# A change to a kernel

A Trainium2 kernel in raw Bass. Each change is traced through the code before it is run; then its result is given, and at the end why.

## The inputs

From the reference program:

~~~python
D_MODEL = 1024
BATCH = 1
SEQ = 256
DEPTH = 2
GRID_W = 64
CTX_LEN = 256
RET_HEADS = 4
RET_DK = 128
RET_DV = 256
RET_CHUNK = 128
RET_GAMMA_EXP0 = 5
NA_HEADS = 8
NA_DH = 64
NA_KH_MAX = 8
NA_KW = 16
FOU_GROUPS = 4
FOU_DG = 128
N_BRANCH = 3
D_FF = 2816
ROPE_BASE = 10000.0
LN_EPS = 1e-6
RET_QK_W = RET_HEADS * RET_DK
RET_V_W = RET_HEADS * RET_DV
NA_W = NA_HEADS * NA_DH
FOU_W = FOU_GROUPS * FOU_DG
SPLIT_SIZES = (RET_QK_W, RET_QK_W, RET_V_W, RET_V_W, NA_W, NA_W, NA_W, FOU_W, N_BRANCH * D_MODEL)
SPLIT_POINTS = tuple(sum(SPLIT_SIZES[:i + 1]) for i in range(len(SPLIT_SIZES) - 1))
D_IN = sum(SPLIT_SIZES)
DEEPNORM_ALPHA = (2 * DEPTH) ** 0.25
DEEPNORM_BETA = (8 * DEPTH) ** -0.25
kernel_name = 'hybrid_retention_natten_fnet_prefix_trunk'
~~~

The reference program's inputs, by name, type and shape:

~~~text
x: float32 [1, 256, 1024]
c: float32 [1, 1024]
ctx: float32 [1, 256, 1024]
c_ctx: float32 [1024]
ada_w: float32 [2, 1024, 9216]
ada_b: float32 [2, 9216]
ln_w: float32 [2, 3, 1024]
ln_b: float32 [2, 3, 1024]
ffa_w1: float32 [2, 1024, 2816]
ffa_w3: float32 [2, 1024, 2816]
ffa_w2: float32 [2, 2816, 1024]
mix_w_in: float32 [2, 1024, 8192]
ret_decay_logit: float32 [2, 2, 4]
ret_gn_w: float32 [2, 1024]
ret_gn_b: float32 [2, 1024]
ret_w_out: float32 [2, 1024, 1024]
na_rpb: float32 [2, 8, 15, 31]
na_w_out: float32 [2, 512, 1024]
fou_w_out: float32 [2, 512, 1024]
mix_w_o: float32 [2, 1024, 1024]
ffb_w1: float32 [2, 1024, 2816]
ffb_w3: float32 [2, 1024, 2816]
ffb_w2: float32 [2, 2816, 1024]
~~~

## The kernel

This version passes the check below. Parts that the changes do not touch are left out, as marked.

~~~python
import itertools
from contextlib import ExitStack
import concourse.bass as bass
from concourse import mybir
F32 = mybir.dt.float32
F32R = mybir.dt.float32r
ALU = mybir.AluOpType
ACT = mybir.ActivationFunctionType
AXX = mybir.AxisListType.X
P = 128
D = 1024
KD = D // P
SEQ = CTX = 256
TOK = SEQ + CTX
NT = TOK // P
LT = SEQ // P
DEPTH = 2
FF = 2816
KF = FF // P
GRID_W = 64
ROWS = SEQ // GRID_W
RH, DK, DV = 4, 128, 256
NH, DH = 8, 64
FG = 4
RPB_R, RPB_C = 15, 31
TAB = 128
EPS = 1e-6
ALPHA = float((2 * DEPTH) ** 0.25)
C_RQ, C_RK, C_RV, C_RG = 0, 512, 1024, 2048
C_NQ, C_NK, C_NV, C_FU, C_GT = 3072, 3584, 4096, 4608, 5120
RING = 4
TAIL = RING
UN = 1024
SUBS = 3 * DEPTH
AR = 2
HEAD = 7
# ... lines 37 to 42 stand in the diff
    return ([(p, 0, SEQ) for p in range(HEAD)] + [(p, 0, TOK) for p in range(HEAD, KF)] +
            [(p, SEQ, TOK) for p in range(HEAD)])
def ret_steps(l):
    first = [(r, 0, SEQ) for r in (*range(KD), *range(12, 16), *range(8, 12))]
    return first + [(r, SEQ, TOK) for r in ((*range(KD), *range(12, 16)) if l < DEPTH - 1 else ())] + [(r, SEQ, TOK) for r in range(8, 12)]
def ret_slots(l):
# ... lines 49 to 56 stand in the diff
    at, u = {}, 0
    def put(name, n):
        nonlocal u
        at[name] = u
        u += n
    put("first", N_FIRST)
    for l in range(DEPTH):
        two = 2 if l < DEPTH - 1 else 1
        put(("w13", 3 * l), 2 * len(ffn_steps(3 * l)))
        put(("w2", 3 * l), 2 * KF)
        put(("ret_in", l), len(ret_steps(l)))
# ... lines 68 to 76 left out
    return at
def trunk(nc, io, out):
    AT = plan()
    END = AT["end"]
    ctx = ExitStack()
    with ctx:
        def sem(name):
            return ctx.enter_context(nc.semaphore(name))
        def sb(name, shape, dt=F32, scope=ctx):
            return scope.enter_context(nc.sbuf_tensor(name, shape, dt))
        ps = ctx.enter_context(nc.psum_tensor("ps", [P, 8, 512], F32))
# ... lines 88 to 94 stand in the diff
        mean256 = sb("mean256", [P, P])
        gnw = sb("gnw", [P, DEPTH, KD])
        gnb = sb("gnb", [P, DEPTH, KD])
        lgt = sb("lgt", [P, DEPTH * 2 * RH])
        small = sb("small", [P, 6, DEPTH * 2 * RH])
        c2 = sb("c2", [P, 2, KD])
        st = sb("st", [P, 2, 2, 12])
        mv = sb("mv", [P, 2, NT, 4])
        vmean = sb("vmean", [P, 2, RH])
        rvs = sb("rvs", [P, 36, LT])
        rve, nhalf = rvs[:, 0:4], rvs[:, 4]
# ... lines 106 to 143 left out
        with Scope() as mix:
            rgz = sb("rgz", [P, KD, TOK], scope=mix)
            with Scope() as s:
                kq = sb("kq", [P, 8, TOK], scope=s)
# ... lines 148 to 150 left out
                rq2 = sb("rq2", [P, 2, 2, SEQ], scope=s)
# ... lines 152 to 169 left out
        tab = nc.dram_tensor("rpb_table", [DEPTH, NH, RPB_R, TAB], F32).ap()
        loaded = [sem(f"loaded{i}") for i in range(RING)]
        w_rounded, w_split, unit_done = sem("w_rounded"), sem("w_split"), sem("unit_done")
        c_in, ident_in, const_in, pad_zero, pad_in, tab_in, dist_in, dft_in, adab_in = [
            sem(n) for n in ("c_in", "ident_in", "const_in", "pad_zero", "pad_in", "tab_in", "dist_in", "dft_in", "adab_in")]
        x_in, ctx_in, tables_set, c_turned, c_sig, c_silu = [sem(n) for n in ("x_in", "ctx_in", "tables_set", "c_turned", "c_sig", "c_silu")]
        scale_copied, shift_turned, shift_taken, shift_ctx = [sem(n) for n in ("scale_copied", "shift_turned", "shift_taken", "shift_ctx")]
        lg_abs, lg_exp, lg_ready = sem("lg_abs"), sem("lg_exp"), sem("lg_ready")
        ada_loaded = [sem(f"ada_loaded{i}") for i in range(AR)]
        ada_step, adab_turned, adab_copied, adab_ready = [sem(n) for n in ("ada_step", "adab_turned", "adab_copied", "adab_ready")]
        gbias_in, first_mm, ada_mm, mod_taken, gate_ready, mods_ready = [sem(n) for n in ("gbias_in", "first_mm", "ada_mm", "mod_taken", "gate_ready", "mods_ready")]
        y_tile, ln_in, post_stat, post_rstd, x_ready = [sem(n) for n in ("y_tile", "ln_in", "post_stat", "post_rstd", "x_ready")]
        pre_stat, pre_rstd, pre_norm, h_turned, h_mod, h_hi, h_lo = [
            sem(n) for n in ("pre_stat", "pre_rstd", "pre_norm", "h_turned", "h_mod", "h_hi", "h_lo")]
        y_half, h_mod_vec, slot_free = sem("y_half"), sem("h_mod_vec"), sem("slot_free")
        ff_sig, ff_gate, ff_mul = sem("ff_sig"), sem("ff_gate"), sem("ff_mul")
# ... lines 186 to 192 stand in the diff
        f_one, f_onec, f_two, f_hi, f_lo = [sem(n) for n in ("f_one", "f_onec", "f_two", "f_hi", "f_lo")]
        bias_in = [sem(f"bias_in{i}") for i in range(4)]
        bias_masked, nq_zero, nv_zero, nq_copied = [sem(n) for n in ("bias_masked", "nq_zero", "nv_zero", "nq_copied")]
        n_score, n_max, n_exp, n_norm, n_turn, n_turnc, n_out, n_hi, n_lo = [
            sem(n) for n in ("n_score", "n_max", "n_exp", "n_norm", "n_turn", "n_turnc", "n_out", "n_hi", "n_lo")]
        o_hi, o_lo = sem("o_hi"), sem("o_lo")
        g_sig, g_sum = sem("g_sig"), sem("g_sum")
        dve_step, pool_step = sem("dve_step"), sem("pool_step")
        stored = sem("stored")
        def tiles(i):
            return NT if i < SUBS - 2 else LT
# ... lines 204 to 239 left out
        def slots(i):
# ... lines 241 to 244 left out
        def in_banks(i):
            return [h_bank(i, t) + j for t in range(LT) for j in range(2)]
# ... lines 247 to 255 left out
        def half_step(i, p, half):
            if i == SUBS - 1 or p >= HEAD:
                return p
            return p if half == 0 else KF + p
        def stage0(i):
            return sum((KF if j % 3 != 1 else KD) * (2 if both(j) else 1) for j in range(i))
        RET = [len(ret_steps(l)) for l in range(DEPTH)]
        in0 = [0, RET[0] + 8]
        X_UNITS = 16
        r_items = [[(h, s) for h in range(RH) for s in range(2 if l < DEPTH - 1 else 1)] for l in range(DEPTH)]
        n_items = [[(2 * pr + a, s, q) for pr in range(NH // 2) for s in range(2 if l < DEPTH - 1 else 1) for q in range(LT) for a in range(2)]
                   for l in range(DEPTH)]
        f_items = [[(gr, s) for gr in range(FG) for s in range(2 if l < DEPTH - 1 else 1)] for l in range(DEPTH)]
# ... lines 269 to 275 stand in the diff
        def streams(i):
            return 2 if tiles(i) == NT else 1
        def early(l):
            return 2 // (len(r_items[l]) // RH)
        def key_n(item):
            return TOK if item[1] == 0 else CTX
        def chunks(i):
            if i < 0:
                return [(0, 0)]
            return [(i, 2)] + ([(i + 1, 0), (i + 1, 1)] if i + 1 < SUBS else [])
        def ada0(i):
            return KD * sum(len(chunks(j)) for j in range(-1, i))
# ... lines 288 to 298 left out
        ada_ops = list(itertools.accumulate((chunk_streams(s, w) for i in range(-1, SUBS) for s, w in chunks(i) for _ in range(KD)),
                                            initial=0))
        def load_bias(queue, l, h):
            for r in range(ROWS):
                row = (l * NH + h) * RPB_R + 7 - r
                src = bass.AP(tab.tensor, offset=row * TAB, ap=[[1, GRID_W], [TAB, ROWS], [1, GRID_W]])
                part = (r % 2) * GRID_W
                queue.dma_start(bias[part:part + GRID_W, h % 4, r // 2, :].rearrange("p (r c) -> p r c", r=ROWS), src)\
# ... lines 307 to 309 left out
        def _(sp):
            def unit(u, src):
                if u >= N_FIRST + RING:
                    sp.wait_ge(w_split, u - RING + 1)
                elif u >= RING:
                    sp.wait_ge(unit_done, u - RING + 1)
                s = u % RING
                k = src.shape[1]
                sp.dma_start(raw[:, s, :].rearrange("p (k n) -> p k n", k=k), src).then_inc(loaded[s], 16)
            def ada_load(i, n):
                s, w = chunks(i)[n // KD]
                kt, m = n % KD, ada0(i) + n
                if m >= AR:
                    sp.wait_ge(ada_step, ada_ops[m - AR + 1])
                sp.dma_start(araw[:, m % AR, :], io["ada_w"][s // 3, kt * P:(kt + 1) * P, bass.ds((s % 3 * 3 + w) * D, D)])\
                  .then_inc(ada_loaded[m % AR], 16)
            def gate_bias(i):
                if i:
                    sp.wait_ge(gate_ready, gate_halves(i))
                c = (i % 3 * 3 + 2) * D
                sp.dma_start(gbias[:], io["ada_b"][i // 3, c:c + D].partition_broadcast(P)).then_inc(gbias_in, 16)
            def rows(w, c0, n, k0=0, k1=KD):
                return w[k0 * P:k1 * P, bass.ds(c0, n)].rearrange("(k p) n -> p k n", p=P)
            sp.dma_start(crow[:, 0], io["c"].rearrange("a (k p) -> (a k) p", p=P)).then_inc(c_in, 16)
            sp.dma_start(crow[:, 1], io["c_ctx"].rearrange("(k p) -> k p", p=P)).then_inc(c_in, 16)
            for u in range(N_FIRST):
                ada_load(-1, u)
                unit(u, io["ada_w"][0, u * P:(u + 1) * P, D:2 * D].rearrange("(k p) n -> p k n", p=P))
            def ln_params(i):
                if i % 3 == 1:
                    sp.wait_ge(unit_done, AT["wo", i // 3])
                    sp.wait_ge(g_sum, 5 + 40 * (i // 3 + 1))
                elif i >= 1:
                    sp.wait_ge(x_ready, post0(i))
                sp.dma_start(lnw[:], io["ln_w"][i // 3, i % 3].partition_broadcast(P)).then_inc(ln_in, 16)
                sp.dma_start(lnb[:], io["ln_b"][i // 3, i % 3].partition_broadcast(P)).then_inc(ln_in, 16)
            def ffn(i):
# ... lines 347 to 352 left out
                for q, (p, lo, hi) in enumerate(ffn_steps(i)):
                    unit(u + 2 * q, rows(w1, p * P, P))
                    upto = min(n_ada, sum(pace[:max(q - 4, 0)]) + AR)
                    for n in range(issued, upto):
                        ada_load(i, n)
                    issued = upto
                    unit(u + 2 * q + 1, rows(w3, p * P, P))
                    if i == 0 and q == 2:
                        for t in range(LT):
                            sp.dma_start(x[:, LT + t, :], io["ctx"][0, t * P:(t + 1) * P, :]).then_inc(ctx_in, 16)
                    if q == 4:
                        gate_bias(i)
                assert issued == n_ada
                ln_params(i)
                u = AT["w2", i]
# ... lines 368 to 379 stand in the diff
                for j in range(4):
                    unit(AT["fu", l] + j, rows(win, C_FU + j * P, P))
                gate_bias(i)
                u = AT["na_in", l]
                for n in range(AR):
                    ada_load(i, n)
                for gi, c0 in enumerate((C_NK, C_NQ)):
                    for j in range(4):
                        unit(u + 4 * gi + j, rows(win, c0 + j * P, P))
                for j in range(4):
                    unit(AT["nv", l] + j, rows(win, C_NV, 512, 2 * j, 2 * j + 2))
                    if j:
                        ada_load(i, AR + j - 1)
                for n in range(AR + 3, MERGE_ADA):
                    ada_load(i, n)
                for h in range(4, NH):
                    sp.wait_ge(n_max, n0[l] + len(n_items[l]) // 4 * (h // 2 - 2) + 3 + h % 2)
                    load_bias(sp, l, h)
                u = AT["merge", l]
                for mm in range(KD):
                    c = mm * P
                    v = u + 5 * mm
                    unit(v, rows(win, c + C_GT, P))
                    unit(v + 1, rows(io["ret_w_out"][l], c, P))
                    unit(v + 2, rows(win, c + (C_GT + D), P))
                    unit(v + 3, rows(io["na_fou_w_out"][l], c, P))
                    for n in range(MERGE_LOADS[l][mm]):
                        ada_load(i, MERGE_ADA + sum(MERGE_LOADS[l][:mm]) + n)
                    unit(v + 4, rows(win, c + (C_GT + 2 * D), P))
                for q in range(KD):
                    unit(AT["wo", l] + q, rows(io["mix_w_o"][l], 0, D, q, q + 1))
# ... lines 411 to 415 left out
            sp.wait_ge(x_ready, post0(SUBS - 1) + 1)
            sp.dma_start(out[0, 0:P, :], x[:, 0, :]).then_inc(stored, 16)
            for h in range(2):
                sp.wait_ge(x_ready, post0(SUBS - 1) + 2 + h)
                sp.dma_start(out[0, P:2 * P, h * 512:(h + 1) * 512], x[:, 1, h * 512:(h + 1) * 512]).then_inc(stored, 16)
            sp.wait_ge(stored, 16 * 3)
        @block.scalar
        def _(act):
# ... lines 424 to 456 left out
            def stage(i, u, src, n, q):
                sh_ = (stage_m if i % 3 == 1 else stage_f)[0]
                half, k0 = divmod(q, n)
# ... lines 460 to 465 left out
                else:
                    act.wait_ge(ff_mul, 2 + ff0(i) + half_step(i, k0, half) + 1)
                A.activation(sh_[:, q % slots(i)], src[:, k0, half * SEQ:(half + 1) * SEQ], ACT.Copy).then_inc(stage_hi, 1)
            def down(i, u, src, n):
                for q in range(TAIL, n * (2 if both(i) else 1)):
                    if n == KF or q < n:
                        rounded(u + q)
                    stage(i, u, src, n, q)
# ... lines 474 to 513 left out
            def ffn(i):
                u, m = AT["w13", i], ff0(i)
                B, steps = in_banks(i), ffn_steps(i)
                for q, (p, lo, hi) in enumerate(steps):
                    v, j = u + 2 * q, q % 2
                    if htiles(i) == NT and q in (3, 5):
                        normalise(i, 2 + q // 4)
                    if q >= len(steps) - TAIL:
                        stage(i, AT["w2", i], g, KF, q - (len(steps) - TAIL))
                    rounded(v + 4)
                    act.wait_ge(unit_done, v + 1)
                    act.wait_ge(ff_mul, m + q + 1)
                    A.activation(sgf[:, j, lo:hi], ps[:, B[2 * j], lo:hi], ACT.Sigmoid).then_inc(ff_sig, 1)
                    if htiles(i) == NT and q in (3, 5):
                        modulate(i, 2 + q // 4)
                    if i == 0:
                        tables(q)
# ... lines 531 to 538 stand in the diff
                    act.dma_start(gnw[:, l, :], io["ret_gn_w"][l].rearrange("(k p) -> p k", p=P), allow_slow_non_contiguous=True).then_inc(const_in, 16)
                    act.dma_start(gnb[:, l, :], io["ret_gn_b"][l].rearrange("(k p) -> p k", p=P), allow_slow_non_contiguous=True).then_inc(const_in, 16)
                elif q == HEAD + 4 + DEPTH:
                    act.dma_start(lgt[:], io["ret_decay_logit"].rearrange("l d h -> (l d h)").partition_broadcast(P)).then_inc(const_in, 16)
                    act.wait_ge(pad_in, 16 * DEPTH)
                    for l in range(DEPTH):
                        act.dma_start(tab[l].rearrange("h r c -> (h r) c"), pad[:, l, :]).then_inc(tab_in, 16)
                elif q == HEAD + 7 + DEPTH:
                    act.wait_ge(tab_in, 16 * DEPTH)
                    act.wait_ge(const_in, 16 * N_CONST)
                    A.activation(small[:, 0], lgt[:], ACT.Abs).then_inc(lg_abs, 1)
                    act.wait_ge(lg_abs, 1)
# ... lines 551 to 559 left out
            def retention(l):
# ... lines 561 to 564 left out
                for t, (h, s) in enumerate(items):
# ... lines 566 to 571 left out
                    A.activation(rq2[:, t % 2], y, ACT.Square).then_inc(r_sq, 1)
                    A.copy(kq[:, h::4, s * SEQ:(s + 1) * SEQ], y).then_inc(r_raw, 1)
            def attention(l, N):
                items, b = n_items[l], n0[l]
# ... lines 576 to 605 left out
            def mixer(l):
                i, N = 3 * l + 1, mid(l)
                u = AT["ret_in", l]
                for j in range(RET[l]):
# ... lines 610 to 622 left out
                for p in range(4):
                    act.wait_ge(in_copied, 4 + in0[l] + max(n for n, (r, a, b) in enumerate(ret_steps(l)) if r // 2 == p) + 1)
# ... lines 625 to 637 left out
                for t, (gr, s) in enumerate(f_items[l]):
# ... lines 639 to 705 left out
        def _(pool):
# ... lines 707 to 712 left out
            def rstd(which, i, t, done):
# ... lines 714 to 721 left out
                link(G.tensor_tensor(m[:, 3:4], m[:, 0:1], m[:, 2:3], ALU.mult))
                G.tensor_scalar(m[:, 3:4], m[:, 3:4], -1.0, None, ALU.mult).then_inc(done, 1)
# ... lines 724 to 737 left out
            for l in range(DEPTH):
# ... lines 739 to 751 left out
                for h in range(NH):
                    pool.wait_ge(bias_in[h % 4], 16 * ROWS * (l * NH // 4 + h // 4 + 1))
                    b = bias[:, h % 4].rearrange("p q (r c) -> p (q r) c", c=GRID_W)
                    G.tensor_tensor(b, b, wmask[:].unsqueeze(1).broadcast_to([P, LT * ROWS, GRID_W]), ALU.add)\
# ... lines 756 to 759 left out
        def _(dve):
# ... lines 761 to 775 left out
            def ada(i, n):
# ... lines 777 to 779 left out
                for st in range(chunk_streams(s, w)):
                    c = c2[:, st, kt:kt + 1]
                    if kt == 0:
                        if m:
                            dve.wait_ge(ada_mm, ada_sums(i) + (0, gate_halves(i + 1) - gate_halves(i), gate_halves(i + 1) - gate_halves(i) + mod_sums(i))[n // KD])
                        ins = V.tensor_scalar(acc[:, st], araw[:, m % AR], c, None, ALU.mult)
                    else:
                        dve.wait_ge(ada_step, ada_ops[m - 1] + st + 1)
                        ins = V.scalar_tensor_tensor(out=acc[:, st], in0=araw[:, m % AR], scalar=c, in1=acc[:, st], op0=ALU.mult, op1=ALU.add)
                    ins.then_inc(ada_step, 1)
            def take_gates(i, st, banks):
                dve.wait_ge(gbias_in, 16 * (i + 1))
                for h in range(2):
                    dve.wait_ge(ada_mm, ada_sums(i) + 2 * st + h + 1)
                    w = slice(h * 512, (h + 1) * 512)
                    V.scalar_tensor_tensor(out=gateB[:, st, w], in0=ps[:, banks[h], :], scalar=float(DV), in1=gbias[:, w], op0=ALU.mult,
                                           op1=ALU.add).then_inc(gate_ready, 1)
            def take_mods(s, w, bank, scale):
                ns = htiles(s) // LT
                c = s % 3 * 3 * KD + w * KD
                y = ps[:, bank, w * 2 * KD:(w + 1) * 2 * KD].rearrange("p (k s) -> p k s", k=KD)
                b = adaT[:, s // 3, c:c + KD].unsqueeze(2).broadcast_to([P, KD, ns])
                V.scalar_tensor_tensor(out=modT[:, s % 2, w, :, 0:ns], in0=y[:, :, 0:ns], scalar=scale, in1=b, op0=ALU.mult,
# ... lines 803 to 829 left out
            def stats(src, which, i, t, done):
                for k in range(2):
                    ins = V.bn_stats(st[:, which, t % 2, 6 * k:6 * k + 6], src[:, k * 512:(k + 1) * 512])
# ... lines 833 to 840 left out
            def residual_half(i, t, h):
# ... lines 842 to 848 left out
                link(V.scalar_tensor_tensor(out=a[:, w], in0=ps[:, b + h, :], scalar=1.0 if k % 3 == 1 else 0.5,
                                            in1=gateB[:, t // LT, w], op0=ALU.mult, op1=ALU.mult))
                link(V.scalar_tensor_tensor(out=a[:, w], in0=x[:, t, w], scalar=ALPHA, in1=a[:, w], op0=ALU.mult, op1=ALU.add))
# ... lines 852 to 855 left out
            def normalise(i, t):
                dve.wait_ge(pre_rstd, pre0(i) + t + 1)
                dve.wait_ge(pre_norm, pre0(i) + t)
                V.tensor_scalar(tB[:, t % 2], x[:, t], mv[:, 1, t, 0:1], mv[:, 1, t, 2:3], ALU.subtract, ALU.mult).then_inc(pre_norm, 1)
            def modulate(i, t):
# ... lines 861 to 865 left out
                for k in range(KD):
                    ins = V.tensor_scalar(tB[:, t % 2, k * P:(k + 1) * P], y[:, k], modT[:, i % 2, 1, k, s:s + 1],
                                          modT[:, i % 2, 0, k, s:s + 1], ALU.mult, ALU.add)
                ins.then_inc(h_mod_vec, 1)
            def residual(i, t):
# ... lines 871 to 884 left out
                link(V.scalar_tensor_tensor(out=a, in0=ps[:, b:b + 2].rearrange("p a n -> p (a n)"),
                                            scalar=1.0 if k % 3 == 1 else 0.5, in1=gateB[:, t // LT], op0=ALU.mult, op1=ALU.mult))
                link(V.scalar_tensor_tensor(out=a, in0=x[:, t], scalar=ALPHA, in1=a, op0=ALU.mult, op1=ALU.add))
                stats(a, 0, k, t, post_stat)
            def front(i, t):
                a = tA[:, t % 2]
                dve.wait_ge(post_stat, post0(i - 1) + t + 1)
                link(V.scalar_tensor_tensor(out=a, in0=a, scalar=mv[:, 0, t, 0:1], in1=lnw[:], op0=ALU.subtract, op1=ALU.mult))
                dve.wait_ge(post_rstd, post0(i - 1) + t + 1)
                n = 2 if i == SUBS and t == 1 else 1
                for h in range(n):
                    w = slice(h * D // n, (h + 1) * D // n)
                    V.scalar_tensor_tensor(out=x[:, t, w], in0=a[:, w], scalar=mv[:, 0, t, 2:3], in1=lnb[:, w], op0=ALU.mult,
# ... lines 898 to 973 left out
            def stage(i, src, n, q):
                sh_, sl_ = stage_m if i % 3 == 1 else stage_f
                half, k0 = divmod(q, n)
                dve.wait_ge(stage_hi, stage0(i) + q + 1)
                V.tensor_tensor(sl_[:, q % slots(i)], src[:, k0, half * SEQ:(half + 1) * SEQ], f(sh_[:, q % slots(i)]),
                                ALU.subtract).then_inc(stage_lo, 1)
            def down(i, u, src, n):
                if n == KD:
                    for q in range(TAIL, KD):
                        split(u + q)
                        stage(i, src, n, q)
                    mixer_mods(i, 1, 0)
                    if both(i):
# ... lines 987 to 989 left out
                        for q in range(KD, 2 * KD):
                            stage(i, src, n, q)
# ... lines 992 to 994 left out
                for q in range(TAIL, n * (2 if both(i) else 1)):
                    split(u + q)
                    stage(i, src, n, q)
# ... lines 998 to 1011 left out
            def ffn(i):
                u, m = AT["w13", i], ff0(i)
                B, steps = in_banks(i), ffn_steps(i)
                n_ada, n = KD * len(chunks(i)), 0
                pace, gate_step = (FFN_ADA, 12) if i + 1 < SUBS else (LAST_ADA, 9)
                for q, (p, lo, hi) in enumerate(steps):
                    v, j = u + 2 * q, q % 2
                    sgb = sgf[:, j, lo:hi]
                    if i == 0 and q == HEAD + 8 + DEPTH:
# ... lines 1021 to 1035 left out
                    V.tensor_tensor(sgb, sgb, ps[:, B[2 * j], lo:hi], ALU.mult).then_inc(ff_gate, 1)
# ... lines 1037 to 1041 left out
                    V.tensor_tensor(g[:, p, lo:hi], sgb, ps[:, B[2 * j + 1], lo:hi], ALU.mult).then_inc(ff_mul, 1)
# ... lines 1043 to 1048 left out
                    for _ in range(pace[q]):
# ... lines 1050 to 1053 left out
            def decay_logs():
                dve.wait_ge(lg_exp, 1)
                link(V.tensor_scalar(small[:, 2], small[:, 1], 2.0, None, ALU.add))
                link(V.reciprocal(small[:, 3], small[:, 2]))
                link(V.tensor_tensor(small[:, 2], small[:, 1], small[:, 3], ALU.mult))
                link(V.tensor_tensor(small[:, 3], small[:, 2], small[:, 2], ALU.mult))
                link(V.tensor_scalar(small[:, 4], small[:, 3], 1.0 / 15, None, ALU.mult))
                for c in (13, 11, 9, 7, 5, 3):
                    link(V.scalar_tensor_tensor(out=small[:, 4], in0=small[:, 4], scalar=1.0 / c, in1=small[:, 3],
                                                op0=ALU.add, op1=ALU.mult))
                link(V.tensor_scalar(small[:, 4], small[:, 4], 1.0, -2.0, ALU.add, ALU.mult))
                link(V.tensor_tensor(small[:, 4], small[:, 4], small[:, 2], ALU.mult))
# ... lines 1066 to 1075 stand in the diff
                ff_, bb = 2 * l * RH + h, (2 * l + 1) * RH + h
                d = dec[:, h % 2, 0:2]
                link(V.tensor_scalar(d, dist[:, 0], small[:, 5, ff_:ff_ + 1], None, ALU.mult))
                V.scalar_tensor_tensor(out=d, in0=dist[:, 1], scalar=small[:, 5, bb:bb + 1], in1=d, op0=ALU.mult,
                                       op1=ALU.add).then_inc(dec_arg, 1)
            def decays(l):
                dve.wait_ge(dist_in, 16 * (l + 1))
                for h in range(early(l)):
                    dec_first(l, h)
            def probs(l, t):
                items, b = r_items[l], r0[l]
                per = len(items) // RH
# ... lines 1088 to 1097 left out
                V.scalar_tensor_tensor(out=rp[:, t % 2, 0:n], in0=y, scalar=float(DK ** -0.5), in1=dec[:, h % 2, 0:n],
                                       op0=ALU.mult, op1=ALU.mult).then_inc(r_prob, 1)
            def retention(l):
# ... lines 1101 to 1105 left out
                def finish(t):
# ... lines 1107 to 1110 left out
                    for a in range(2):
                        k = 2 * h + a
                        ins = V.scalar_tensor_tensor(out=kq[:, 4 * a + h, w], in0=ps[:, 7, 0:SEQ], scalar=gnw[:, l, k:k + 1],
                                                     in1=kq[:, 4 * a + h, w], op0=ALU.mult, op1=ALU.mult)
                    ins.then_inc(r_taken, 1)
                    dve.wait_ge(r_taken, b + t + 1)
                    for a in range(2):
                        k = 2 * h + a
                        ins = V.scalar_tensor_tensor(out=rgz[:, k, w], in0=kq[:, 4 * a + h, w], scalar=gnb[:, l, k:k + 1],
                                                     in1=rgz[:, k, w], op0=ALU.add, op1=ALU.mult)
# ... lines 1121 to 1132 left out
            def attention(l, N):
                items, b = n_items[l], n0[l]
                per = len(items) // NH
                def invert(t):
# ... lines 1137 to 1139 left out
                    V.tensor_scalar(w, w, nmax[:, t % 3, 3:4], None, ALU.mult).then_inc(n_norm, 1)
                def maximum(t):
# ... lines 1142 to 1149 left out
                    V.tensor_scalar(nmax[:, t % 3, 1:2], nmax[:, t % 3, 0:1], -1.0, None, ALU.mult).then_inc(n_max, 1)
# ... lines 1151 to 1163 left out
                        low(6, 2)
                    if t >= 5 and (t - 4) % (2 * per) == 0:
                        pr = (t - 4) // (2 * per) - 1
                        dve.wait_ge(n_hi, 4 * l + pr + 1)
                        V.tensor_tensor(al[:, pr, 0:N], ps[:, 4 + pr % 2, 0:N], f(ah[:, pr, 0:N]), ALU.subtract).then_inc(n_lo, 1)
                    if 0 <= t - (len(items) - RING) < RING:
                        split(AT["merge", l] + t - (len(items) - RING))
            def copy_in(dst, u, idx):
                dve.wait_ge(unit_done, u + 1)
                V.tensor_copy(dst, ps[:, idx % 4, 0:dst.shape[-1]]).then_inc(in_copied, 1)
            def mixer(l):
# ... lines 1175 to 1186 stand in the diff
                        front(i, 2)
                    if n == 5:
                        front(i, 3)
                    if n == 10:
                        rest(i, 2)
                    if n == 14:
                        rest(i, 3)
                    split(u + n + 4)
                    dst = rgz[:, r, lo:hi] if r < KD else kq[:, r - KD, lo:hi]
                    dve.wait_ge(unit_done, u + n + 1)
                    V.tensor_copy(dst, ps[:, bank, lo:hi]).then_inc(in_copied, 1)
                for p in range(4):
                    dve.wait_ge(rg_sig, 4 * l + p + 1)
                    w = rgz[:, 2 * p:2 * p + 2, 0:N]
                    V.tensor_tensor(w, w, rp[:, p % 2].rearrange("p a n -> p (a n)").rearrange("p (a n) -> p a n", a=2)[:, :, 0:N],
                                    ALU.mult).then_inc(rg_silu, 1)
# ... lines 1203 to 1206 left out
                for t in range(NT):
# ... lines 1208 to 1216 left out
                    link(V.tensor_scalar(m, m, 1.0 / DV, None, ALU.mult))
# ... lines 1218 to 1254 left out
                for mm in range(KD):
                    v, q = u + 5 * mm, 5 + 40 * l + 5 * mm
                    z = rgz[:, mm, 0:N]
                    def gated(w, out, bank, uu):
                        dve.wait_ge(g_sig, 3 + 24 * l + 3 * mm + w + 1)
                        dve.wait_ge(unit_done, v + uu)
                        V.tensor_tensor(out, sg[:, w, 0:N], ps[:, bank, 0:N], ALU.mult).then_inc(g_sum, 1)
# ... lines 1262 to 1269 left out
                    for n, (w, bank) in enumerate(((1, 3), (2, 4))):
                        if n:
                            split(v + 8)
                        gated(w, sg[:, w, 0:N], bank, 4)
# ... lines 1274 to 1284 left out
            dve.sem_inc(in_copied, 4)
# ... lines 1286 to 1288 left out
            V.tensor_tensor(c2[:], ps[:, 5, 0:2 * KD].rearrange("p (a k) -> p a k", a=2), c2s, ALU.mult).then_inc(c_silu, 1)
# ... lines 1290 to 1299 left out
        def _(pe):
            T = nc.tensor
            def three(out, a, b, start, stop):
                T.matmul(out, a[0], b[0], start=start, stop=False)
                T.matmul(out, a[0], b[1], start=False, stop=False)
                return T.matmul(out, a[1], b[0], start=False, stop=stop)
            def ready(u):
                pe.wait_ge(w_split, u + 1)
            def form_a(u, bank, src, n, kts=KD, row=0, last=True, n0=0, src_at={}):
                s = u % RING
                if row == 0:
                    ready(u)
                for kt in range(kts):
                    if kt in src_at:
                        pe.wait_ge(*src_at[kt])
                    c = (row + kt) * P
                    ins = three(ps[:, bank, n0:n], (wh[:, s, c:c + P], wl[:, s, c:c + P]),
                                (src[0][:, kt, n0:n], src[1][:, kt, n0:n]), kt == 0, kt == kts - 1)
                if last:
                    ins.then_inc(unit_done, 1)
            def first(u):
                s = u % RING
                pe.wait_ge(loaded[s], 16 * (u // RING + 1))
                for h in range(2):
                    ins = T.matmul(ps[0:2, h, :], c2[:, :, u], raw[:, s, h * 512:(h + 1) * 512], start=u == 0, stop=u == KD - 1)
                ins.then_inc(unit_done, 1)
            def shift_turn(st):
# ... lines 1327 to 1329 left out
                for k in range(KD):
                    ins = T.transpose(ps[:, 6 + k // 4, (k % 4) * P:(k % 4 + 1) * P], acc[:, st, k * P:(k + 1) * P], ident[:])
                ins.then_inc(shift_turned, 1)
            def ada_gates(i, st, banks):
                pe.wait_ge(ada_step, ada_ops[ada0(i) + KD])
                for h in range(2):
                    T.matmul(ps[:, banks[h], :], mean256[:], acc[:, st, h * 512:(h + 1) * 512], start=True, stop=True).then_inc(ada_mm, 1)
            def ada_mods(i, w, bank):
                pe.wait_ge(ada_step, ada_ops[ada0(i) + (w + (2 if i >= 0 else 1)) * KD])
                for k in range(KD):
                    for st in range(htiles(i + 1) // LT):
                        c = 2 * (w * KD + k) + st
                        ins = T.matmul(ps[:, bank, c:c + 1], acc[:, st, k * P:(k + 1) * P], mean256[:, 0:1], start=True, stop=True)
                ins.then_inc(ada_mm, 1)
            def ada_turns(i, w):
                pe.wait_ge(ada_step, ada_ops[ada0(i) + (w + 2) * KD])
                for st in range(htiles(i + 1) // LT):
                    for k in range(KD):
                        ins = T.transpose(ps[:, free_bank(i, st) + k // 4, (k % 4) * P:(k % 4 + 1) * P], acc[:, st, k * P:(k + 1) * P], ident[:])
                ins.then_inc(ada_mm, 1)
            def mixer_turn(i, w, st):
                pe.wait_ge(ada_step, ada_ops[ada0(i) + (w + 2) * KD])
                before = 4 * (i // 3) + w * (htiles(i + 1) // LT) + st
                if before:
                    pe.wait_ge(mod_taken, before)
                b0 = mod_bank(w, st)
                for k in range(KD):
                    ins = T.transpose(ps[:, b0 + k // 4, (k % 4) * P:(k % 4 + 1) * P], acc[:, st, k * P:(k + 1) * P], ident[:])
                ins.then_inc(ada_mm, 1)
            def turn(i, t):
                b = h_bank(i, t)
                pe.wait_ge(pre_norm, pre0(i) + t + 1)
                for k in range(KD):
                    ins = T.transpose(ps[:, b + k // 4, (k % 4) * P:(k % 4 + 1) * P], tB[:, t % 2, k * P:(k + 1) * P], ident[:])
# ... lines 1364 to 1399 left out
            def down(i, u, n):
# ... lines 1401 to 1412 left out
                for q in range(total - TAIL):
                    half, k0 = divmod(q, n)
# ... lines 1415 to 1417 left out
                    if n == KF and half:
# ... lines 1419 to 1422 left out
                    for t in range(LT * half, LT * half + LT):
# ... lines 1424 to 1426 left out
                for t in range(t0, t0 + LT):
                    if t > t0 and not both(i):
# ... lines 1429 to 1435 left out
                        continue
# ... lines 1437 to 1444 left out
            def ffn(i):
                u, m = AT["w13", i], ff0(i)
                B, src = in_banks(i), (hh, hl)
# ... lines 1448 to 1452 left out
                for q, (p, lo, hi) in enumerate(ffn_steps(i)):
                    v, j = u + 2 * q, q % 2
                    if hi == TOK and lo == 0:
                        pe.wait_ge(h_lo, pre0(i + 1))
                    pe.wait_ge(ff_mul, m + q + 1)
                    form_a(v, B[2 * j], src, hi, n0=lo)
# ... lines 1459 to 1470 left out
                    form_a(v + 1, B[2 * j + 1], src, hi, n0=lo)
# ... lines 1472 to 1507 left out
            def ret_scores(l, t):
# ... lines 1509 to 1512 left out
                for j, kt in enumerate(range(NT) if s == 0 else range(LT, NT)):
                    ins = T.matmul(ps[:, 2 * (t % 2) + j // 2, (j % 2) * SEQ:(j % 2 + 1) * SEQ],
                                   kq[:, h, kt * P:(kt + 1) * P], kq[:, 4 + h, s * SEQ:(s + 1) * SEQ],
                                   start=True, stop=True)
                ins.then_inc(r_score, 1)
            def retention(l):
                items, b = r_items[l], r0[l]
                def values(t):
# ... lines 1521 to 1525 left out
                    for a in range(2):
                        for j, kt in enumerate(kts):
# ... lines 1528 to 1530 left out
                            ins = T.matmul(ps[:, 4 + t % 2, a * SEQ:(a + 1) * SEQ], rv[:, kt, c:c + P], rp[:, t % 2, j],
                                           start=j == 0, stop=j == len(kts) - 1)
                    ins.then_inc(r_out, 1)
                def variance(t):
# ... lines 1535 to 1537 left out
                    for q in range(LT):
                        for a in range(2):
                            ins = T.matmul(ps[:, 6, q:q + 1], rq2[:, t % 2, a, q * P:(q + 1) * P], mean256[:, 0:1],
                                           start=a == 0, stop=a == 1)
                    ins.then_inc(r_var, 1)
                def spread(t):
# ... lines 1544 to 1546 left out
                    for q in range(LT):
                        ins = T.matmul(ps[:, 7, q * P:(q + 1) * P], rve[:, t % 4, q:q + 1].broadcast_to([P, P]), ident[:],
# ... lines 1549 to 1563 left out
                pe.wait_ge(in_copied, in0[l] + 1 + RET[l])
                form_a(AT["fu", l], 0, (hh, hl), mid(l))
                spread(last - 1)
                variance(last)
                pe.wait_ge(in_copied, in0[l] + 1 + RET[l] + 1)
                form_a(AT["fu", l] + 1, 1, (hh, hl), mid(l))
                spread(last)
            def attention(l):
                items, b = n_items[l], n0[l]
                per = len(items) // NH
                def scores(t):
# ... lines 1575 to 1578 left out
                    T.matmul(ps[:, SCORE_BANKS[t % 3], 0:key_n(items[t])], nq[:, q_slot(h), c:c + P],
                             nk[:, h // 2, s * SEQ:TOK], start=True, stop=True).then_inc(n_score, 1)
                def turned(t):
# ... lines 1582 to 1584 left out
                    for j in range(key_n(items[t]) // P):
                        w = slice(j * P, (j + 1) * P)
                        ins = T.transpose(ps[:, 2 + t % 2, w], prob[:, t % 4, w], ident[:])
                    ins.then_inc(n_turn, 1)
                def values(t):
# ... lines 1590 to 1596 left out
                    for j, kt in enumerate(kts):
                        ins = T.matmul(ps[:, 4 + pr % 2, c:c + P], nv[:, kt, h], probT[:, t % 2, j * P:(j + 1) * P],
# ... lines 1599 to 1602 left out
                for t in range(len(items) + 4):
                    if t < len(items):
                        scores(t)
                    if 3 <= t < len(items) + 3:
                        turned(t - 3)
                    if t == len(items):
                        form_a(AT["merge", l], 7, (hh, hl), mid(l))
                    if t >= 4:
                        values(t - 4)
            def mixer(l):
                i, N, src = 3 * l + 1, mid(l), (hh, hl)
                c0 = in0[l] + 1
                def inputs(u, idx, n, j0=0):
                    for j in range(j0, 4):
# ... lines 1617 to 1640 stand in the diff
                        turn(i, 3)
                def rv_banks(t):
                    if t in (0, 3):
                        pe.wait_ge(in_copied, c0 + 3 + RET[l])
                        pe.wait_ge(rope_done, 8 * (l + 1))
                def nv_banks(t):
                    pe.wait_ge(nq_copied, 4 * l + t + 1)
                def first_scores():
                    pe.wait_ge(rv_copied, NT * l + 1)
                    ret_scores(l, 0)
                token_form(AT["rv", l], KD, D, rv_tile, (1, 2, 0, 3), rv_banks, {NT - 2: first_scores})
                retention(l)
                for j in range(2, 4):
                    pe.wait_ge(in_copied, c0 + RET[l] + j)
                    form_a(AT["fu", l] + j, j, src, N)
                pe.wait_ge(r_fin, r0[l] + len(r_items[l]))
                for t in range(len(f_items[l]) + 1):
                    if t < len(f_items[l]):
                        gr, s = f_items[l][t]
                        pe.wait_ge(in_copied, c0 + 3 + RET[l] + gr + 1)
# ... lines 1661 to 1664 left out
                        for a in range(2):
                            c = s * SEQ + a * P
                            ins = T.matmul(ps[:, 4 + t % 2, a * SEQ:(a + 1) * SEQ], fu[:, gr, c:c + P], dft_d[:], start=True, stop=True)
                        ins.then_inc(f_one, 1)
                    if t == 1:
                        pe.wait_ge(in_copied, c0 + 3 + RET[l] + 1)
                        form_a(AT["na_in", l], 0, src, TOK)
                    if t >= 1:
# ... lines 1673 to 1676 left out
                        for a in range(2):
                            for part in range(2):
                                ins = T.matmul(ps[:, 6 + v % 2, 0:SEQ], fA[:, v % 2, a, part * P:(part + 1) * P],
# ... lines 1680 to 1682 left out
                pe.wait_ge(in_copied, c0 + 3 + RET[l] + 4)
                inputs(u, RET[l] + 4, TOK, 1)
                inputs(u + 4, RET[l] + 8, N)
# ... lines 1686 to 1692 left out
                for mm in range(KD):
                    v, sgn, smn = u + 5 * mm, 24 * l + 3 * mm, 40 * l + 5 * mm
                    pe.wait_ge(g_sig, sgn + 1)
                    if mm:
                        form_a(v, 0, src, N)
                    pe.wait_ge(g_sum, smn + 1)
                    form_a(v + 1, 1, (oh, ol), N, src_at={0: (o_lo, 3 * l + 1), 4: (o_lo, 3 * l + 2), 6: (o_lo, 3 * l + 3)} if mm == 0 else {})
                    pe.wait_ge(g_sig, sgn + 2)
                    form_a(v + 2, 2, src, N)
# ... lines 1702 to 1706 left out
                    form_a(v + 3, 3, (ah, al), N, kts=4, last=False)
                    form_a(v + 3, 4, (fh, fl), N, kts=4, row=4)
                    pe.wait_ge(g_sig, sgn + 3)
                    form_a(v + 4, 5, src, N)
# ... lines 1711 to 1715 left out
            for a in range(2):
                T.transpose(ps[:, 5, a * KD:(a + 1) * KD], crow[:, a], ident[0:KD, 0:KD]).then_inc(c_turned, 1)
            pe.wait_ge(c_silu, 1)
            for u in range(N_FIRST):
                first(u)
                if u == RING - 1:
                    pe.wait_ge(adab_in, 16 * DEPTH)
                    for l in range(DEPTH):
                        T.transpose(ps[:, 6, l * 72:(l + 1) * 72], adarow[:, l, :], ident[0:72, 0:72]).then_inc(adab_turned, 1)
# ... lines 1725 to 1729 left out
            for k in range(KD):
                c = 2 * (KD + k)
                ins = T.transpose(ps[:, 0, c:c + 2], gateB[0:2, 0, k * P:(k + 1) * P], ident[0:2, 0:2])
            ins.then_inc(first_mm, 1)
            shift_turn(1)
            pe.sem_inc(ada_mm, 1)
            pe.wait_ge(mods_ready, 2)
            for l in range(DEPTH):
                ffn(3 * l)
                mixer(l)
                ffn(3 * l + 2)
def constants():
# ... lines 1742 to 1748 stand in the diff
    freq = (f32(10000.0) ** (-np.arange(q, dtype=f32) / f32(q))).astype(f32)
    for half, p in enumerate((pos // GRID_W, pos % GRID_W)):
        ang = p.astype(f32)[None, :] * freq[:, None]
# ... lines 1752 to 1762 stand in the diff
    n = np.arange(SEQ)
    ang = 2 * np.pi * (np.outer(n, n) % SEQ) / SEQ
    s = 1 / np.sqrt(SEQ * P)
    both = np.stack([np.cos(ang) * s, -np.sin(ang) * s], 1).astype(f32)
    k["k_dft_n"] = np.ascontiguousarray(both.reshape(2, P, 2, SEQ).transpose(1, 0, 2, 3))
    cq = GRID_W - 1 - np.arange(P) % GRID_W
    start = np.clip(cq - 8, 0, GRID_W - 16)
    ck = np.arange(GRID_W)
    inside = (ck[None] >= start[:, None]) & (ck[None] < start[:, None] + 16)
    k["k_wmask"] = np.where(inside, 0, -1e30).astype(f32)
    key = (np.arange(2)[None, :, None] * P + np.arange(P)[:, None, None]).astype(f32)
    qry = np.arange(SEQ, dtype=f32)[None, None, :]
    k["k_dist"] = np.ascontiguousarray(np.stack([np.maximum(qry - key, 0), np.maximum(key - qry, 0),
# ... lines 1776 to 1780 left out
def kernel(**inputs):
    import numpy as np
# ... lines 1783 to 1786 left out
    both = [("na_fou_w_out", np.concatenate([inputs["na_w_out"], inputs["fou_w_out"]], axis=1))]
    for name, a in [(n, inputs[n]) for n in _INS] + both + list(constants().items()):
        a = np.ascontiguousarray(a)
# ... lines 1790 to 1795 left out
~~~

## The check

Each version is built for the chip and then run in the instruction-level simulator with its race detector on. The run must end, and the outputs must be finite and agree with the reference within bounds. A version can fail by a data race, a semaphore race, a deadlock, NaN or inf, wrong values, a read of memory that it has not written, or a refusal by the build. The simulator fills memory that was never written with NaN and refuses most reads of bytes that still belong to an earlier tile. The race detector takes semaphore waits and drains, with what follows from them, as order. Queue order serves between TensorE's matmuls and transposes, except in the row-tile case below; on another engine it does not order a compute instruction's write after an earlier compute instruction's read, whatever the distance. It also counts as data races, when nothing orders them, two engines on one PSUM bank and 32-partition quadrant, reads included; two matmuls from different row tiles of one tiling mode into one bank and quadrant; and two Pool instructions in which different Q7 cores both read or both write the same 16 partitions, the cores being counted from each operand's start partition. A wait on an engine's compute instruction covers its earlier compute instructions. Most reads of SBUF or PSUM bytes last written under another tensor's name are refused, padding included.

## Change 1, to the kernel above

~~~diff
--- before.py
+++ after.py
@@ -37,6 +37,7 @@
 FFN_ADA = (0,) * HEAD + (2, 2, 2, 2, 0) * 3 + (0,) * HEAD
 LAST_ADA = (1,) * KD + (0,) * (KF - KD)
 N_FIRST = KD
+ROPE_0, ROPE_LAG = KD, 5
 def ffn_steps(i):
     if i == SUBS - 1:
         return [(p, 0, SEQ) for p in range(KF)]
@@ -49,8 +50,8 @@
     out, j = [], 0
     for n, (r, lo, hi) in enumerate(ret_steps(l)):
         out.append(("unit", n, r, lo, hi))
-        if KD + 2 <= n < KD + 10:
-            out.append(("rope", j, ret_steps(l)[n - 2][0] - KD))
+        if ROPE_0 + 3 <= n < ROPE_0 + 11:
+            out.append(("rope", j, ret_steps(l)[n - 3][0] - KD))
             j += 1
     return out
 def plan():
@@ -88,7 +89,6 @@
         adaT = sb("adaT", [P, DEPTH, 72])
         modT = sb("modT", [P, 2, 2, KD, 2])
         ident = sb("ident", [P, P])
-        swap = sb("swap", [P, P])
         ropeC = sb("ropeC", [P, SEQ])
         ropeS = sb("ropeS", [P, SEQ])
         wmask = sb("wmask", [P, GRID_W])
@@ -186,7 +186,7 @@
         stage_hi, stage_lo = sem("stage_hi"), sem("stage_lo")
         in_copied, rv_copied, nv_copied = sem("in_copied"), sem("rv_copied"), sem("nv_copied")
         rg_sig, rg_silu = sem("rg_sig"), sem("rg_silu")
-        rope_mm, rope_done = sem("rope_mm"), sem("rope_done")
+        rope_swapped, rope_done = [sem(f"rope_swapped{i}") for i in range(2)], sem("rope_done")
         dec_arg, dec_exp, dec_ready = sem("dec_arg"), sem("dec_exp"), sem("dec_ready")
         rv_tile, nv_tile, r_score, r_prob, r_out, r_sq, r_raw, r_var, r_vare, r_rstd, r_spread, r_taken, r_fin = [
             sem(n) for n in ("rv_tile", "nv_tile", "r_score", "r_prob", "r_out", "r_sq", "r_raw", "r_var", "r_vare", "r_rstd", "r_spread", "r_taken", "r_fin")]
@@ -269,7 +269,7 @@
         r0 = [0, len(r_items[0])]
         n0 = [0, len(n_items[0])]
         f0 = [0, len(f_items[0])]
-        N_CONST = 9
+        N_CONST = 8
         SCORE_BANKS = (0, 1, 6)
         def q_slot(h):
             return 4 * (h % 2) + h // 2
@@ -368,12 +368,24 @@
                 for q in range(KF * (2 if both(i) else 1)):
                     k0 = q % KF
                     unit(u + q, w2[k0 * P:(k0 + 1) * P, :].rearrange("(k p) n -> p k n", p=P))
+            def rope_swap(l, j):
+                n = ROPE_0 + j
+                t, to = kq[:, ret_steps(l)[n][0] - KD, 0:SEQ], rq2[:, j % 2, 1]
+                sp.wait_ge(in_copied, 4 + in0[l] + n + 1)
+                if j >= 2:
+                    sp.wait_ge(rope_done, 8 * l + j - 1)
+                q = DK // 4
+                for a in range(4):
+                    b = a ^ 1
+                    sp.dma_start(to[a * q:(a + 1) * q], t[b * q:(b + 1) * q]).then_inc(rope_swapped[j % 2], 16)
             def mixer(l):
                 i = 3 * l + 1
                 win = io["mix_w_in"][l]
                 u = AT["ret_in", l]
                 for n, (r, lo, hi) in enumerate(ret_steps(l)):
                     c0 = C_RG if r < KD else C_RK - KD * P if r < 12 else C_RQ - 12 * P
+                    if ROPE_0 + ROPE_LAG <= n < ROPE_0 + ROPE_LAG + 8:
+                        rope_swap(l, n - ROPE_0 - ROPE_LAG)
                     unit(u + n, rows(win, c0 + r * P, P))
                 for k in range(KD):
                     unit(AT["rv", l] + k, rows(win, C_RV, D, k, k + 1))
@@ -531,8 +543,8 @@
                     rounded(v + 5)
                 down(i, AT["w2", i], g, KF)
             def tables(q):
-                if HEAD <= q < HEAD + 4:
-                    dst, name = ((swap, "k_swap"), (ropeC, "k_rope_c"), (ropeS, "k_rope_s"), (wmask, "k_wmask"))[q - HEAD]
+                if HEAD <= q < HEAD + 3:
+                    dst, name = ((ropeC, "k_rope_c"), (ropeS, "k_rope_s"), (wmask, "k_wmask"))[q - HEAD]
                     act.dma_start(dst[:], io[name]).then_inc(const_in, 16)
                 elif HEAD + 4 <= q < HEAD + 4 + DEPTH:
                     l = q - HEAD - 4
@@ -1066,10 +1078,10 @@
                 V.scalar_tensor_tensor(out=small[:, 5], in0=lgt[:], scalar=0.0, in1=small[:, 4], op0=ALU.min,
                                        op1=ALU.add).then_inc(lg_ready, 1)
                 dve.wait_ge(lg_ready, 1)
-            def rope(l, j, k, bank):
+            def rope(l, j, k):
                 t = kq[:, k, 0:SEQ]
-                dve.wait_ge(rope_mm, 8 * l + j + 1)
-                V.tensor_tensor(rq2[:, j % 2, 0], ps[:, bank, 0:SEQ], ropeS[:], ALU.mult)
+                dve.wait_ge(rope_swapped[j % 2], 16 * 4 * (4 * l + j // 2 + 1))
+                V.tensor_tensor(rq2[:, j % 2, 0], rq2[:, j % 2, 1], ropeS[:], ALU.mult)
                 link(V.tensor_tensor(t, t, ropeC[:], ALU.mult))
                 V.tensor_tensor(t, t, rq2[:, j % 2, 0], ALU.add).then_inc(rope_done, 1)
             def dec_first(l, h):
@@ -1175,12 +1187,12 @@
                 i, N = 3 * l + 1, mid(l)
                 u = AT["ret_in", l]
                 B = in_banks(i)
-                for n, slot in enumerate(ret_slots(l)):
-                    bank = B[n % 4]
+                for slot in ret_slots(l):
                     if slot[0] == "rope":
-                        rope(l, slot[1], slot[2], bank)
+                        rope(l, slot[1], slot[2])
                         continue
                     _, n, r, lo, hi = slot
+                    bank = B[n % 4]
                     if n == 0:
                         residual(i, 3)
                     if n == 2:
@@ -1617,24 +1629,14 @@
                         pe.wait_ge(in_copied, c0 + idx + j)
                         form_a(u + j, j, src, n)
                 u = AT["ret_in", l]
-                B, slots = in_banks(i), ret_slots(l)
+                B = in_banks(i)
                 pe.wait_ge(h_lo, pre0(i) + LT)
-                for m, slot in enumerate(slots):
-                    if m >= 4:
-                        before = slots[m - 4]
-                        if before[0] == "unit":
-                            pe.wait_ge(in_copied, c0 + 3 + before[1] + 1)
-                        else:
-                            pe.wait_ge(rope_done, 8 * l + before[1] + 1)
-                    if slot[0] == "rope":
-                        _, j, k = slot
-                        pe.wait_ge(in_copied, c0 + 3 + KD + j + 1)
-                        T.matmul(ps[:, B[m % 4], 0:SEQ], swap[:], kq[:, k, 0:SEQ], start=True, stop=True).then_inc(rope_mm, 1)
-                        continue
-                    _, n, r, lo, hi = slot
+                for n, (r, lo, hi) in enumerate(ret_steps(l)):
+                    if n >= 4:
+                        pe.wait_ge(in_copied, c0 + 3 + n - 3)
                     if n == X_UNITS:
                         pe.wait_ge(h_lo, pre0(i + 1))
-                    form_a(u + n, B[m % 4], src, hi, n0=lo)
+                    form_a(u + n, B[n % 4], src, hi, n0=lo)
                     if n == 7:
                         turn(i, 2)
                     if n == 11:
@@ -1742,7 +1744,6 @@
     import numpy as np
     f32 = np.float32
     k = {"k_ident": np.eye(P, dtype=f32)}
-    swap = np.zeros((P, P), f32)
     C, S = np.zeros((P, SEQ), f32), np.zeros((P, SEQ), f32)
     pos = np.arange(SEQ)
     q = DK // 4
@@ -1752,11 +1753,8 @@
         for a in range(2):
             rows = slice(half * 2 * q + a * q, half * 2 * q + (a + 1) * q)
             C[rows], S[rows] = np.cos(ang), np.sin(ang)
-        for j in range(q):
-            m = half * 2 * q + j
-            swap[m + q, m] = -1
-            swap[m, m + q] = 1
-    k["k_swap"], k["k_rope_c"], k["k_rope_s"] = swap, C, S
+        S[half * 2 * q:half * 2 * q + q] *= -1
+    k["k_rope_c"], k["k_rope_s"] = C, S
     d = np.arange(P)
     ang = 2 * np.pi * (np.outer(d, d) % P) / P
     k["k_dft_d"] = np.concatenate([np.cos(ang), np.sin(ang)], 1).astype(f32)
~~~

### Trace

1. The diff, in order.
 - Constants: `ROPE_0, ROPE_LAG = KD, 5`, so 8 and 5.
 - `ret_slots`: rope j now follows unit n = 11 + j (before, n = 10 + j), and its row comes from step n - 3.
 - SBUF tensor `swap` removed; semaphore `rope_mm` becomes `rope_swapped0/1`; `N_CONST` goes from 9 to 8.
 - SP: new `rope_swap(l, j)`, four DMAs from `kq[:, k, 0:SEQ]` into `rq2[:, j % 2, 1]`, issued ahead of unit n for n in 13..20.
 - ACT `tables`: three constant loads instead of four.
 - DVE `rope`: waits on `rope_swapped[j % 2]` and reads `rq2[:, j % 2, 1]` instead of PSUM.
 - DVE mixer: `bank = B[n % 4]` with n now the unit number.
 - PE mixer: swap matmuls gone; banks by n; waits on `in_copied` only.
 - `constants`: `k_swap` gone, sign folded into S.

2. Constants count. `q` = 7, 8, 9 load ropeC, ropeS and wmask. Step `q` = 10 matches neither `HEAD <= q < HEAD + 3` nor `HEAD + 4 <= q`, so it loads nothing. Then gnw and gnb make 2 per layer (4), and lgt makes 1. The total is 3 + 4 + 1 = 8, which equals `N_CONST`. This closes.

3. Arithmetic of the swap. The old matrix gave out[m] = -t[m + q] for the first quarter of a half, and out[m + q] = t[m]. The new DMAs send block a from block a ^ 1 with q = 32, so out[0:32] = t[32:64] and out[32:64] = t[0:32]. S is negated on rows 0..31 and 64..95, the `half * 2 * q` ranges. The products are the same. The operands are SBUF with partitions in dim 0, which a DMA may address at any start. This closes.

4. PE banks. Unit n writes `B[n % 4]`, and from n = 4 it waits for `in_copied >= c0 + 3 + n - 3`. With c0 = in0 + 1 that is 4 + in0 + (n - 3), the count after unit n - 4 has been copied. DVE reads the same `B[n % 4]`. The rope steps hold no bank now, so the removed `rope_done` wait guards nothing here. This closes.

5. Does a swap read its source early or overwrite a buffer in use? Swap j waits for `in_copied >= 4 + in0 + (8 + j) + 1`, the count after unit 8 + j. That unit has r = 12 + j for j = 0..3, then 8..11, the same k that `ret_slots` names by step n - 3. For j >= 2 it also waits for `rope_done >= 8l + j - 1`, the end of rope j - 2, the last reader of that half of `rq2`. DVE waits for 64 x (4l + j // 2 + 1), four DMAs of 16 per swap on one parity. The Trainium skill says only the full increment means that all data landed, and the full 64 is awaited. DVE rewrites `t` only after that. Data order closes.

6. Can SP and DVE wait on each other? The DVE slot order around the first rope is unit 11, rope 0, unit 12, rope 1. Within unit slot n the printed order is `split(u + n + 4)`, a wait on `unit_done`, the copy. Unit 11 therefore runs `split(u + 15)` before rope 0.
 SP order: swap 0, unit 13, swap 1, unit 14, swap 2, unit 15. Swap 2 has `sp.wait_ge(rope_done, 8 * l + 1)`, which only rope 0 can meet.
 So SP issues unit 15's load after rope 0, while DVE reaches rope 0 after `split(u + 15)`. The body of `split` is left out, but it forms the low part of the weight unit that SP loads into `raw`, and its count `w_split` is what lets `unit` reuse a ring slot. A split of unit 15 needs that load. In layer 0, l = 0: `rope_done` is 0, SP needs 1, and DVE stands in slot 11. This is a cycle.

7. Does anything else load unit 15 sooner? The only loads for `ret_in` are `unit(u + n, ...)` in this loop, and SP's waits run in sequence. `raw` has RING = 4 slots, so unit 15 follows the split of unit 11, but it is still issued only after swap 2. PE cannot help: it does not raise `rope_done`. The cycle stands.

8. Independent of the hidden body of `split`: does each layer issue all eight swaps? For l = 0, `ret_steps` has 8 + 4 + 4 = 16, then 12, then 4: 32 steps, so n = 13..20 all occur. For l = 1 the middle tuple is empty, so 16 + 4 = 20 steps, n = 0..19. The test `13 <= n < 21` then holds for n = 13..19, giving j = 0..6. The lines after the loop go straight to the `rv` units, so swap 7 is never issued.
 DVE's `ret_slots(1)` gives ropes at n = 11..18, all eight. Rope 7 waits for `rope_swapped[1] >= 64 x (4 + 3 + 1)` = 512. Layer 0 gives 4 x 64 = 256 and layer 1 gives j = 1, 3, 5, which is 192: 448 in all. That wait can never be met, whatever the schedule.

9. Other places. The first DMA write into `rq2` follows `in_copied` for unit 8, itself after PE work and DVE copies of the mixer, so the earlier layout's DVE and PE accesses lie behind it. No printed line shows an unordered one. Removing `swap` frees space.

10. Weighing. No race appears on the printed lines before the stall. Layer 0 should stop with SP on `rope_done` and DVE on the load of unit 15; even if that were passed, layer 1 lacks 64 counts on `rope_swapped[1]`. Both are certain on every schedule, so the forecast is a deadlock.

Verdict before the run: it deadlocks (chance of passing: 2 in 100).

### Result

The version deadlocked.

~~~text
DeadlockException: Deadlock detected!
simulate(): machine quiescent with 27 timeline(s) still parked — deadlock:
  core 0 I-12747: parked on SemWait { wait: SyncWait { sync_type: semaphore, id: 161, ant_name: Some("in_copied"), wait_mode: sem_ge_imm, wait_value: Some(16), wait_reg: None }, receive_overhead_ns: 12 }
  core 0 I-2329: parked on SemWait { wait: SyncWait { sync_type: semaphore, id: 101, ant_name: Some("loaded1"), wait_mode: sem_ge_imm, wait_value: Some(512), wait_reg: None }, receive_overhead_ns: 4 }
  core 0 I-379: parked on SemWait { wait: SyncWait { sync_type: semaphore, id: 168, ant_name: Some("rope_done"), wait_mode: sem_ge_imm, wait_value: Some(1), wait_reg: None }, receive_overhead_ns: 0 }
  core 0 I-5240: parked on SemWait { wait: SyncWait { sync_type: semaphore, id: 180, ant_name: Some("r_vare"), wait_mode: sem_ge_imm, wait_value: Some(1), wait_reg: None }, receive_overhead_ns: 35 }
[cut]
~~~

## Trying a fix

Step 6 holds: `rope_done` wanting 1 is SP at swap 2, and `loaded1` wanting 512 is unit 125, `ret_in` unit 15, held behind it. Step 8's missing swap waits in layer 1. Each swap must move one unit later, and layer 1's tail swaps must fall among the `rv` loads.

~~~diff
--- before.py
+++ after.py
@@ -38,5 +38,5 @@
 LAST_ADA = (1,) * KD + (0,) * (KF - KD)
 N_FIRST = KD
-ROPE_0, ROPE_LAG = KD, 5
+ROPE_0, ROPE_LAG = KD, 6
 def ffn_steps(i):
     if i == SUBS - 1:
@@ -389,4 +389,6 @@
                     unit(u + n, rows(win, c0 + r * P, P))
                 for k in range(KD):
+                    if ROPE_0 + ROPE_LAG <= RET[l] + k < ROPE_0 + ROPE_LAG + 8:
+                        rope_swap(l, RET[l] + k - ROPE_0 - ROPE_LAG)
                     unit(AT["rv", l] + k, rows(win, C_RV, D, k, k + 1))
                 for j in range(4):
~~~

Swap j now follows the load of unit 13 + j, the last one that rope j - 2 needs. In layer 1, swaps 6 and 7 precede `rv` units 0 and 1, so `rope_swapped[1]` reaches 512. Layer 0 has 32 steps and issues no swap twice. Left-out lines likely split `rv` units in that order. The remaining risk is an unprinted earlier use of the bytes of `rq2`, which the deadlock may have hidden. Chance of passing: 84 in 100.

The patched version passed the check.

The run confirms that both layers complete with the later swaps; no chip ran the patched version. It cures the fault and gives up one unit of lead per swap. "Each swap must move one unit later" is too wide: swaps 0 and 1 wait for no rope (`if j >= 2:`). That the `rv` units follow `ret_in` in split order rested on left-out lines. Neither hunk was tested alone.

## Why change 1 failed

A wait placed in an in-order queue of loads must not depend on a load queued behind it; that rule follows from the code. Before the change PE made the swap, and SP had no wait on `rope_done` among these loads. The Trainium skill lists unsatisfiable semaphore waits among the causes of hangs, and says that the issuing sequencer does a DMA's waiting, so a chip would hang too (not run).

The trace in hindsight. The forecast was right, by the true cause; steps 6 and 8 decide it, and both hold.

Step 6 rested on the left-out body of `split`; the parked wait on `loaded1` shows that unit 15's load was missing. Step 8's second fault is right by count, but the first stall came before it, so no run showed it on its own. Step 9's view of earlier users of `rq2` rested partly on left-out lines; the pass of the patched version found no race there.

To carry over. When an in-order queue of loads gains a wait on a consumer, check which loads that consumer needs before it signals, and that every one of them is issued ahead of the wait. Also check that a loop window still covers every added item in the shorter layer.
